# A change to a kernel

A Trainium2 kernel in Tile for eight cores. Each change is traced through the code before it is run; then its result is given, and at the end why.

## The inputs

From the reference program:

~~~python
D_MODEL = 1024
BATCH = 1
SEQ = 256
DEPTH = 1
HG_HEADS = 4
HG_DK = 128
HG_DV = 128
HG_KEY_WIDTH = HG_HEADS * HG_DK
HG_WIDTH = HG_HEADS * HG_DV
HG_CHUNK = 64
MB_HEADS = 8
MB_DH = 64
MB_WIDTH = MB_HEADS * MB_DH
MB_BLOCK = 256
MB_TOPK = 3
MB_QCHUNK = 16
REL_BUCKETS = 32
REL_MAX_DIST = 128
N_GROUPS = 4
EXPERTS_PER_GROUP = 8
N_EXPERTS = N_GROUPS * EXPERTS_PER_GROUP
TOP_K = 2
EXPERT_HIDDEN = 512
MOE_BLOCK = 128
DN_ALPHA = (2.0 * DEPTH) ** 0.25
DN_BETA = (8.0 * DEPTH) ** -0.25
NORM_EPS = 1e-5
IN_SIZES = (HG_KEY_WIDTH, HG_KEY_WIDTH, HG_WIDTH, HG_WIDTH, MB_WIDTH, MB_WIDTH, MB_WIDTH, D_MODEL, D_MODEL)
IN_COLS = sum(IN_SIZES)
kernel_name = 'hybrid_hgrn2_moba_hmoe_block'
_drawn_inputs = setup_float32
def setup_float32(seed: int = 0) -> dict:
    key = jax.random.key(0)
    ks = jax.random.split(key, 20)
    f32 = jnp.float32
    L = DEPTH
    def normal(k, shape, std):
        return jax.random.normal(k, shape, f32) * std
    col_scale = jnp.concatenate([jnp.full((n,), s, f32) for n, s in
                                 zip(IN_SIZES, (1.0, 1.0, DN_BETA, 1.0, 1.0, 1.0, DN_BETA, 1.0, 1.0))])
    return {
        'x': normal(ks[0], (BATCH, SEQ, D_MODEL), 1.0),
        'w_in': normal(ks[1], (L, D_MODEL, IN_COLS), D_MODEL ** -0.5) * col_scale,
        'b_in': normal(ks[2], (L, IN_COLS), 0.02),
        'lb_logits': normal(ks[3], (L + 1, HG_KEY_WIDTH), 0.5),
        'hg_norm_g': 1.0 + normal(ks[4], (L, HG_WIDTH), 0.1),
        'rel_bias': normal(ks[5], (REL_BUCKETS, MB_HEADS), 0.5),
        'w_proj_a': normal(ks[6], (L, HG_WIDTH, D_MODEL), DN_BETA * HG_WIDTH ** -0.5),
        'w_proj_b': normal(ks[7], (L, MB_WIDTH, D_MODEL), DN_BETA * MB_WIDTH ** -0.5),
        'w_out': normal(ks[8], (L, D_MODEL, D_MODEL), DN_BETA * D_MODEL ** -0.5),
        'ln1_g': 1.0 + normal(ks[9], (L, D_MODEL), 0.1),
        'ln1_b': normal(ks[10], (L, D_MODEL), 0.02),
        'w_group': normal(ks[11], (L, D_MODEL, N_GROUPS), D_MODEL ** -0.5),
        'b_group': normal(ks[12], (L, N_GROUPS), 0.01),
        'w_expert': normal(ks[13], (L, D_MODEL, N_EXPERTS), D_MODEL ** -0.5),
        'b_expert': normal(ks[14], (L, N_EXPERTS), 0.01),
        'w_gate_up': normal(ks[15], (L, N_EXPERTS, D_MODEL, 2 * EXPERT_HIDDEN), D_MODEL ** -0.5),
        'w_down': normal(ks[16], (L, N_EXPERTS, EXPERT_HIDDEN, D_MODEL), DN_BETA * EXPERT_HIDDEN ** -0.5),
        'ln2_g': 1.0 + normal(ks[17], (L, D_MODEL), 0.1),
        'ln2_b': normal(ks[18], (L, D_MODEL), 0.02),
    }
def setup_float32(seed=0):
    import zlib
    import numpy as np
    out = dict(_drawn_inputs(seed))
    spreads = {}
    factors = {'b_in': 4.448,
     'lb_logits': 6.653,
     'hg_norm_g': 3.82,
     'rel_bias': 4.593,
     'b_group': 15.424,
     'b_expert': 22.48,
     'ln2_b': 2.925}
    for name, (base, spread) in spreads.items():
        noise = np.random.default_rng([zlib.crc32(name.encode()), seed]).standard_normal(out[name].shape)
        drawn = base * np.exp(spread * noise) if base else spread * noise
        out[name] = __import__('jax').numpy.asarray(drawn.astype(out[name].dtype))
    for name, factor in factors.items():
        out[name] = (out[name] * factor).astype(out[name].dtype)
    return out
def setup_inputs():
    return {k: jnp.asarray(v).astype(jnp.bfloat16) for k, v in setup_float32(0).items()}
~~~

## The kernel

This version passes the check below. Parts that the changes do not touch are left out, as marked.

~~~python
import contextlib
import math
import ml_dtypes
import numpy as np
import concourse.bass as bass
from concourse import mybir
BF = mybir.dt.bfloat16
F32 = mybir.dt.float32
ALU = mybir.AluOpType
ACTF = mybir.ActivationFunctionType
AX = mybir.AxisListType
ALPHA = 2.0 ** 0.25
EPS = 1e-5
LEVELS = (64, 32, 16, 8, 4, 2, 1)
CAP = 64
DEPTH = 4
N0, N1, N2, N3 = 6, 7, 4, 3
N4 = 48 - N0 - N1 - N2 - N3
GROUPS = [list(range(8))]
def input_shard_spec():
    A = ("core_a", "core_b", "hbm")
    return {
        "w_gate_up": (None, A, None, None),
        "w_down": (None, A, None, None),
        "w_out": (None, A, None),
        "w_proj_a": (None, None, A),
        "w_proj_b": (None, None, A),
    }
def _bucket(d):
    if d < 16:
        return d
    v = np.float32(np.log(np.float32(d) / np.float32(16))) / np.float32(math.log(128 / 16)) * np.float32(16)
    return min(16 + int(np.float32(v)), 31)
def _tables():
    cols, off = [], {}
    def put(name, arr):
        off[name] = sum(c.shape[1] for c in cols)
        cols.append(arr.reshape(128, -1).astype(np.float32))
    mk = np.zeros((32, 6, 32))
    for l, h in enumerate(LEVELS[2:]):
        for s in range(32):
            for t in range(32):
# ... lines 43 to 45 left out
    put("mask", np.tile(mk.reshape(32, 192), (4, 1)))
# ... lines 47 to 58 left out
    for i in range(384):
        if i >= 128:
            oh[_bucket(i - 128), i] = 1
        else:
            oh[32, i] = -1e30
    put("oh", oh[:, ::-1])
# ... lines 65 to 67 left out
    put("rows", rw)
    return np.concatenate(cols, 1).astype(ml_dtypes.bfloat16), off
def kernel(tc, ins, outs):
    nc = tc.nc
    out = outs[0]
    V, S, G, T, Q = nc.vector, nc.scalar, nc.gpsimd, nc.tensor, nc.sync
    tab, off = _tables()
    NT = tab.shape[1]
    tab_d = nc.inline_tensor(tab, name="k_tab")
    SYNC = mybir.DependencyInfo(mybir.DependencyClass.Sync, mybir.DependencyReason.DATA)
    def dep(a, b, why):
        tc.add_manual_dep(a.ins, b.ins.name, SYNC, reason=why)
    with (
        tc.tile_pool(name="w", bufs=1) as wp,
        tc.tile_pool(name="s", bufs=1) as sp,
        tc.tile_pool(name="ps", bufs=8, space=bass.MemoryType.PSUM) as pp,
        tc.tile_pool(name="dr", bufs=1, space=bass.MemoryType.DRAM) as dp,
    ):
        def sb(name, shape, dt=F32, tag=None):
            return sp.tile(shape, dt, name=name, tag=tag or name)
        def psf(name):
            return pp.tile([128, 512], F32, name=name, tag="ps")
        def psb(name):
            return pp.tile([128, 1024], BF, name=name, tag="ps")
        with contextlib.ExitStack() as ctx:
            hgA = sb("hgA", [128, 8, 128], BF)
            mbA = sb("mbA", [128, 4, 256], BF)
            p1r = sb("p1r", [128, 2, 1024], BF)
            x1n = sb("x1n", [128, 8, 256], BF)
            cA = sb("cA", [128, 2, 32])
            p2r = sb("p2r", [128, 2, 1024], BF)
            x2n = sb("x2n", [128, 8, 256], BF)
            recvs = [hgA, mbA, p1r, x1n, cA, p2r, x2n]
            ctx.enter_context(tc.manual_schedule())
            cc = ctx.enter_context(tc.collective(replica_groups=GROUPS, shared_outs=[r[:] for r in recvs], sems=10))
            se = cc.sems
            def xchg(k, dst, src, **kw):
                inc = cc.remote_dma_broadcast_einops(dst, src, remote_sem=se[k], **kw)
                cc.wait_inc(se[k], inc, acquire=[dst])
            S.preload_act_table_set("natural_log_exp_and_others")
            x = sb("x", [128, 2, 1024], BF)
            cst = sb("cst", [128, NT], BF)
            wi = wp.tile([128, 8, 960], BF, name="wi")
            bi = sb("bi", [1, 960], BF)
            ones = sb("ones", [128, 512], BF)
            xsrc = ins["x"][0].rearrange("(a p) d -> p a d", p=128)
            win = ins["w_in"][0]
            loads = []
            def paced(o, i, lag=3):
                c = Q.dma_start(out=o, in_=i)
                if len(loads) >= lag:
                    dep(c, loads[-lag], "keep the queues short")
                loads.append(c)
            def load_t(eng, name, w):
                eng.dma_start(out=cst[:, off[name] : off[name] + w], in_=tab_d[:, off[name] : off[name] + w])
            wgu = wp.tile([128, 4, 8, 1024], BF, name="wgu")
            rows = wgu[0:1, 3].rearrange("o k n -> o (k n)")
# ... lines 125 to 142 left out
            V.tensor_scalar(mown[:, 7], tms[:], 0.0, None, ALU.is_ge)
            for l, h in enumerate(LEVELS):
                c_ = mown[:, 7].rearrange("p (n w) -> p n w", w=2 * h)
                V.tensor_tensor(out=mown[:, l].rearrange("p (n w) -> p n w", w=2 * h), in0=c_, in1=c_[:, :, h - 1 : h].broadcast_to([128, 64 // h, 2 * h]), op=ALU.not_equal)
# ... lines 147 to 161 left out
            boff = {"q": 0, "f": 128, "i": 256, "g": 384, "mq": 512, "mk": 576, "v": 640, "ga": 704, "gb": 832}
            def load_w(name):
                p0, n, base = segs[name]
                paced(wi[:, :, p0 : p0 + n], win[:, bass.ds(base, n)].rearrange("(k p) n -> p k n", p=128))
# ... lines 166 to 170 left out
            G.memset(nhalf[:], -0.5)
            epsr = sb("epsr", [128, 2])
            G.memset(epsr[:, 0:1], 0.0)
            G.memset(epsr[:, 1:2], EPS)
            par = sb("par", [128, 2])
            G.iota(par[:], pattern=[[1, 2]], base=0, channel_multiplier=0, allow_small_or_imprecise_dtypes=True)
            onef = sb("onef", [1, 128])
            G.memset(onef[:], 1.0)
            lnr = sb("lnr", [8, 4, 256], BF)
            for n, nm_ in enumerate(("ln1_g", "ln1_b", "ln2_g", "ln2_b")):
                ap0 = ins[nm_][0:1, :]
                G.dma_start(out=lnr[:, n, :], in_=bass.AP(ap0.tensor, ap0.offset, [[0, 2], [256, 4], [1, 256]]))
# ... lines 183 to 197 left out
            wpa = wp.tile([128, 4, 128], BF, name="wpa")
            wpb = wp.tile([128, 4, 128], BF, name="wpb")
            wo = wp.tile([128, 1024], BF, name="wo")
# ... lines 201 to 203 left out
            wd = wp.tile([128, 4, 4, 1024], BF, name="wd")
            chunks, parts = [], []
            def part_gu(e):
                gu = ins["w_gate_up"][0, e].rearrange("(k p) n -> p k n", p=128)
                for c in range(8):
                    parts.append((wgu[:, e, c], gu[:, c]))
            def part_dn(e, k, n_):
                parts.append((wd[:, e, k, n_], ins["w_down"][0, e].rearrange("(k p) n -> p k n", p=128)[:, k, n_]))
            for e in range(4):
                part_gu(e)
                for c in range(4 if e < 2 else 0):
                    part_dn(e, c, slice(0, 1024))
            for hf in range(2):
                for k in range(2):
                    for e in (2, 3):
                        part_dn(e, slice(2 * k, 2 * k + 2), slice(hf * 512, hf * 512 + 512))
            def stream(n, after=None):
                for i in range(n):
                    o, s_ = parts[len(chunks)]
                    c = Q.dma_start(out=o, in_=s_)
                    if i == 0 and after is not None:
                        dep(c, after, "leave the queues to the exchange")
                    prev = (loads + chunks)[-DEPTH]
                    dep(c, prev, "pace the weight stream")
                    chunks.append(c)
            stream(N0)
            jf = sb("jf", [128, 1])
            def warm(n):
                pw = psf("pwm")
                for _ in range(n):
                    T.matmul(pw[:], lhsT=ones[:, 0:128], rhs=ones[:], start=True, stop=True)
            warm(4)
            xT = sb("xT", [128, 8, 256], BF)
            def x_t(a):
                for kh in range(2):
                    pt_ = psb("xtp")
                    for k in range(4):
                        kk_ = 4 * kh + k
                        T.transpose(pt_[:, k * 128 : (k + 1) * 128], x[:, a, kk_ * 128 : (kk_ + 1) * 128], ident)
                    eng = V.tensor_copy if kh == 0 else S.copy
                    eng(xT[:, 4 * kh : 4 * kh + 4, a * 128 : (a + 1) * 128], pt_[:, 0:512].rearrange("p (k t) -> p k t", k=4))
            x_t(0)
            lbd = sb("lbd1", [1, 2, 128])
            l0 = lbr[:, bass.ds(hv * 128, 128)]
            l1 = lbr[:, bass.ds(hv * 128 + 512, 128)]
            V.tensor_tensor(out=lbd[:, 0], in0=l1, in1=l0, op=ALU.subtract)
            V.tensor_tensor(out=lbd[:, 1], in0=l0, in1=l1, op=ALU.subtract)
            V.tensor_scalar(lbd[:], lbd[:], 40.0, None, ALU.min)
            rbt = sb("rbt", [33, 1], BF)
# ... lines 253 to 255 left out
            V.tensor_copy(xO[:], xT[:, :, bass.ds((pv % 2) * 128, 128)])
            for b0, r0, n_, w_, d_ in ((0, 0, 4, 128, hv * 128), (512, 2048, 3, 64, pv * 64), (704, 3584, 2, 128, pv * 128)):
                src_ = bir[:, r0 : r0 + n_ * (512 if r0 < 3584 else 1024)].rearrange("o (s n) -> o s n", s=n_)
                V.tensor_copy(bi[0:1, b0 : b0 + n_ * w_].rearrange("o (s n) -> o s n", s=n_), src_[:, :, bass.ds(d_, w_)])
            V.tensor_copy(jf[:], par[:, bass.ds(pv % 2, 1)])
            ngr = sb("ngr", [1, 128], BF)
            V.tensor_copy(ngr[:], ngr_[:, bass.ds(hv * 128, 128)])
            def proj_tok(o, lhs, name):
                p0, n, _ = segs[name]
                for k in range(8):
                    T.matmul(o, lhsT=lhs[:, k], rhs=wi[:, k, p0 : p0 + n], start=(k == 0), stop=False)
                T.matmul(o, lhsT=ones[0:1, 0:128], rhs=bi[0:1, boff[name] : boff[name] + n], start=False, stop=True)
            def proj_col(o, rhs, name, ntok):
                p0, n, _ = segs[name]
                for k in range(8):
                    T.matmul(o, lhsT=wi[:, k, p0 : p0 + n], rhs=rhs[:, k], start=(k == 0), stop=False)
                T.matmul(o, lhsT=bi[0:1, boff[name] : boff[name] + n], rhs=ones[0:1, 0:ntok], start=False, stop=True)
            x0 = xT[:, :, 0:128]
            x1_ = xT[:, :, 128:256]
            def b2(ap, n):
                return ap.unsqueeze(1).broadcast_to([ap.shape[0], n, ap.shape[1]])
            def fl(ap):
                return ap.rearrange("p a b -> p (a b)")
            BIGE = float(2.0**62)
# ... lines 280 to 336 left out
            S.activation(eq[:], eq[:], ACTF.Ln, bias=1.0)
            S.activation(eq[:], eq[:], ACTF.Exp, scale=-1.0)
            kb = sb("kb", [128, 2, 128], BF)
            V.tensor_tensor(out=kb[:], in0=ef[:], in1=rf[:], op=ALU.mult)
# ... lines 341 to 344 left out
            E = sb("E", [128, 9, 128], BF)
            QE = sb("QE", [128, 8, 128], BF)
            KE = sb("KE", [128, 7, 128], BF)
            for hlf in (1, 0):
                pe = psf("pe")
                for src, st in ((lhi, True), (llo, False)):
                    T.matmul(pe[:], lhsT=src[:, 0], rhs=fl(mown[:, 4 * hlf : 4 * hlf + 4]), start=st, stop=not st)
                S.activation(fl(E[:, 4 * hlf : 4 * hlf + 4]), pe[:], ACTF.Exp)
                if hlf:
                    pk = psb("pk")
# ... lines 355 to 358 left out
            pe = psf("pe")
            for src, st in ((lhi, True), (llo, False)):
                T.matmul(pe[:, 0:128], lhsT=src[:, 1], rhs=mprev[:], start=st, stop=not st)
            S.activation(E[:, 8], pe[:, 0:128], ACTF.Exp)
            proj_col(pm[0:64, 256:512], xT, "mk", 256)
            V.tensor_tensor(out=QE[:, 4:8], in0=E[:, 4:8], in1=b2(qT[:], 4), op=ALU.mult)
# ... lines 365 to 367 left out
            KP = sb("KP", [128, 128], BF)
# ... lines 369 to 371 left out
            S.mul(mq[:], pm[0:64, 0:256], 0.125)
            S.copy(mk[:], pm[0:64, 256:512])
            pS = psf("pS")
            for b in range(4):
                sl = slice(32 * b, 32 * b + 32)
                for l in range(6):
                    kl = KE[:, 2 + l, sl] if l < 5 else kT[:, 0, sl]
                    ql = QE[:, 2 + l, sl] if l < 5 else qT[:, sl]
                    T.matmul(pS[sl, l * 32 : l * 32 + 32], lhsT=kl, rhs=ql, start=True, stop=True, tile_position=(0, 32 * b))
            pA = psf("pA")
            T.matmul(pA[:, 0:128], lhsT=KP[:], rhs=QE[:, 7], start=True, stop=True)
# ... lines 383 to 385 left out
            pz = psf("pz")
            T.matmul(pz[:, 0:128], lhsT=mq[:, 0:128], rhs=mk[:, 0:128], start=True, stop=False)
            T.matmul(pz[:, 0:128], lhsT=ident, rhs=tb[:, 128:256], start=False, stop=True)
            T.matmul(pz[:, 128:384], lhsT=mq[:, 128:256], rhs=mk[:], start=True, stop=False)
            T.matmul(pz[:, 128:384], lhsT=ident, rhs=tb[:], start=False, stop=True)
            pi = psf("pi")
            proj_tok(pi[:, 0:128], xO, "i")
# ... lines 393 to 402 left out
            S.mul(APv[:], pA[:, 0:128], jf[:])
            S.copy(Asb[0:64, 64:128], pA[0:64, 192:256])
            S.copy(Asb[0:32, 32:64], pA[0:32, 160:192])
            S.copy(Asb[64:96, 96:128], pA[64:96, 224:256])
            for b in range(4):
                sl = slice(32 * b, 32 * b + 32)
                S.copy(Asb[sl, sl], AsT[sl])
            pb = sb("pb", [128, 384], BF)
            rsum = sb("rsum", [128, 2])
            S.activation(pb[:, 0:128], pz[:, 0:128], ACTF.Exp, bias=nm[:, 0:1], accum_out=rsum[:, 0:1])
            S.activation(pb[:, 128:384], pz[:, 128:384], ACTF.Exp, bias=nm[:, 1:2], accum_out=rsum[:, 1:2])
            rr = sb("rr", [128, 2])
            V.reciprocal(rr[:], rsum[:])
# ... lines 416 to 418 left out
            vi = sb("vi", [128, 2, 128], BF)
            S.copy(fl(vi[:]), pi[:, 0:256])
            pv_ = psf("pv")
            proj_tok(pv_[:, 0:64], x0, "v")
# ... lines 423 to 425 left out
            eg = sb("eg", [128, 128])
            S.activation(eg[:], pg[:, 0:128], ACTF.Exp, scale=-1.0)
            po = psf("po")
            T.matmul(po[:, 0:128], lhsT=APv[:], rhs=vi[:, 1], start=True, stop=False)
            T.matmul(po[:, 0:128], lhsT=Asb[:], rhs=vi[:, 0], start=False, stop=True)
            junk = sb("junk", [128, 128])
            ss = sb("ss", [128, 1])
            S.activation(junk[:], po[:, 0:128], ACTF.Square, accum_out=ss[:])
            V.tensor_scalar(eg[:], eg[:], BIGE, None, ALU.min)
            S.activation(eg[:], eg[:], ACTF.Ln, bias=1.0)
            S.activation(eg[:], eg[:], ACTF.Exp, scale=-1.0)
            V.tensor_scalar(ss[:], ss[:], 128 * EPS, None, ALU.add)
            G.tensor_tensor(out=rs_[:], in0=ss[:], in1=nhalf[:], op=ALU.pow)
# ... lines 439 to 444 left out
            V.scalar_tensor_tensor(out=on[:], in0=po[:, 0:128], scalar=rs_[:], in1=gg[:], op0=ALU.mult, op1=ALU.mult)
            def tanh_half(o, i):
                S.activation(o, i, ACTF.Tanh, scale=0.5)
            sg = []
            def gate(nmg):
                pgt = psf("pgt")
                proj_col(pgt[:, 0:256], xT, nmg, 256)
                t = sb("sg_" + nmg, [128, 256])
                tanh_half(t[:], pgt[:, 0:256])
                sg.append(t)
# ... lines 455 to 461 left out
            T.matmul(pmo[0:64, 0:128], lhsT=mv[:, 0], rhs=pT[:, 0:128], start=True, stop=True)
            T.matmul(pmo[0:64, 128:256], lhsT=mv[:, 0], rhs=pT[:, 128:256], start=True, stop=False)
            T.matmul(pmo[0:64, 128:256], lhsT=mv[:, 1], rhs=pT[:, 256:384], start=False, stop=True)
            mo_ = sb("mo_", [64, 256], BF)
            mo_i = V.tensor_copy(mo_[:], pmo[0:64, 0:256])
# ... lines 467 to 473 left out
            cw = sb("cw", [32, 32])
            x2b = sb("x2b", [128, 256], BF)
            lnp = sb("lnp", [128, 4, 256], BF)
            xa = sb("xa", [128, 256], F32, "tl")
            xah = sb("xah", [128, 256], BF)
            xal = sb("xal", [128, 256], BF)
            def layer_norm(n, src, hi, lo):
                pss, pst = [psf("pl") for _ in range(2)], psf("pst")
                st, mv_ = (sb("ln%d%s" % (n, c), [128, w]) for c, w in (("s", 2), ("m", 4)))
                jk, jd = sb("ln%dj" % n, [128, 256], F32, "lnjk"), sb("ln%dd" % n, [128, 256], F32, "lnjd")
                for ps in pss:
                    T.matmul(ps[:, 0:256], lhsT=ident, rhs=hi, start=True, stop=False, skip_group_check=True)
                    T.matmul(ps[:, 0:256], lhsT=ident, rhs=lo, start=False, stop=False, skip_group_check=True)
                for qh in range(2):
                    for ps in pss:
                        for ql in range(2):
                            for a in range(2):
                                c0 = (2 * qh + ql) * 256
                                b0 = 64 * a + 32 * qh
                                T.matmul(ps[b0 : b0 + 32, 0:256], lhsT=cst[:, off["sel"] + 32 * ql : off["sel"] + 32 * ql + 32],
                                         rhs=src[:, a, c0 : c0 + 256], start=False, stop=(ql == 1), tile_position=(0, b0), skip_group_check=True)
                v = pss[1][:, 0:256]
                S.activation(jk[:], pss[0][:, 0:256], ACTF.Square, accum_out=st[:, 1:2])
                V.tensor_scalar(jd[:], v, 1.0, 0.0, ALU.mult, ALU.add, accum_out=st[:, 0:1])
                T.matmul(pst[:, 0:2], lhsT=seltok[:], rhs=st[:], start=True, stop=True)
                V.tensor_copy(mv_[:, 0:2], pst[:, 0:2])
                V.scalar_tensor_tensor(out=mv_[:, 2:3], in0=mv_[:, 0:1], scalar=mv_[:, 0:1], in1=mv_[:, 1:2], op0=ALU.mult, op1=ALU.subtract, reverse1=True)
                S.activation(mv_[:, 3:4], mv_[:, 2:3], ACTF.Sqrt, bias=epsr[:, 1:2])
                V.scalar_tensor_tensor(out=jd[:], in0=v, scalar=mv_[:, 0:1], in1=lnp[:, n], op0=ALU.subtract, op1=ALU.mult)
                V.reciprocal(mv_[:, 3:4], mv_[:, 3:4])
                return jd[:], mv_[:, 3:4]
            xchg(1, mbA[:], mo_[:], repeat="R (j p) f -> S (R p) j f", sizes={"p": 16})
            xchg(0, hgA[:], hg[:], repeat="R p f -> S p R f")
            G.tensor_scalar(xa[:], xs[:], ALPHA, None, ALU.mult)
            G.tensor_copy(xah[:], xa[:])
            G.tensor_tensor(out=xal[:], in0=xa[:], in1=xah[:], op=ALU.subtract)
            stream(N1, mo_i)
            pya = psf("pya")
            for h in range(4):
                T.matmul(pya[:, 0:256], lhsT=wpa[:, h], rhs=hgA[:, 2 * h : 2 * h + 2].rearrange("p a b -> p (a b)"), start=(h == 0), stop=(h == 3))
            pyb = psf("pyb")
            for h in range(4):
                T.matmul(pyb[:, 0:256], lhsT=wpb[:, h], rhs=mbA[:, h], start=(h == 0), stop=(h == 3))
            u1 = sb("u1", [128, 256], F32, "lf")
            u2 = sb("u2", [128, 256])
            ub = sb("ub", [128, 256], BF)
            for a in range(2):
                c = slice(128 * a, 128 * a + 128)
                V.scalar_tensor_tensor(out=u1[:, c], in0=sg[0][:, c], scalar=1.0, in1=pya[:, c], op0=ALU.add, op1=ALU.mult)
                V.scalar_tensor_tensor(out=u2[:, c], in0=sg[1][:, c], scalar=1.0, in1=pyb[:, c], op0=ALU.add, op1=ALU.mult)
                V.tensor_tensor(out=ub[:, c], in0=u1[:, c], in1=u2[:, c], op=ALU.add)
            for h in range(2):
                plr = psf("plr")
                T.matmul(plr[:], lhsT=cst[0:8, off["rows"] : off["rows"] + 128], rhs=lnr[:, 2 * h : 2 * h + 2].rearrange("p a b -> p (a b)"), start=True, stop=True)
                V.tensor_copy(lnp[:, 2 * h : 2 * h + 2].rearrange("p a b -> p (a b)"), plr[:])
            for hf in range(2):
                for a in range(2):
                    po2 = psf("po2")
                    T.matmul(po2[:], lhsT=ub[:, a * 128 : (a + 1) * 128], rhs=wo[:, hf * 512 : hf * 512 + 512], start=True, stop=True)
                    o_p1 = p1[:, a, hf * 512 : hf * 512 + 512]
                    if a == 0:
                        S.mul(o_p1, po2[:], 0.5)
                    else:
                        p1_i = V.tensor_scalar(o_p1, po2[:], 0.5, None, ALU.mult)
                h = slice(hf * 512, hf * 512 + 512)
                xchg((2, 3)[hf], p1r[:, :, h], p1[:, :, h], rearrange="R (S p) a f -> S (R p) a f")
            stream(N2, p1_i)
            S.preload_act_table_set("sqrt_and_others")
            t1, r1 = layer_norm(0, p1r, xah[:], xal[:])
            x1_i = V.scalar_tensor_tensor(out=x1b[:], in0=t1, scalar=r1, in1=lnp[:, 1], op0=ALU.mult, op1=ALU.add)
            xchg(4, x1n[:], x1b[:], repeat="R (b p) f -> S (R p) b f", sizes={"p": 16})
            stream(N3, x1_i)
            x1f = sb("x1f", [128, 256], F32, "ef")
            V.scalar_tensor_tensor(out=x1f[:], in0=t1, scalar=r1, in1=lnp[:, 1], op0=ALU.mult, op1=ALU.add)
            S.preload_act_table_set("natural_log_exp_and_others")
            px = psb("px")
            for hf in range(2):
                T.transpose(px[:, hf * 128 : hf * 128 + 128], x1b[:].rearrange("p (t h) -> p h t", h=2)[:, hf], ident)
            xt1 = sb("xt1", [128, 4, 2, 2, 16], BF)
            S.copy(xt1[:], px[:, 0:256].rearrange("p (h a q t) -> p q h a t", h=2, a=2, q=4))
            plg = psf("plg")
            for q in range(4):
                for hf in range(2):
                    T.matmul(plg[0:32, 0:36], lhsT=xt1[:, q, hf].rearrange("p a t -> p (a t)"), rhs=wr[:, q, hf], start=(q == 0 and hf == 0), stop=False)
            T.matmul(plg[0:32, 0:36], lhsT=ones[0:1, 0:32], rhs=br[:], start=False, stop=True)
            lg = plg[0:32, 0:36]
            warm(8)
            rt = sb("rt", [32, 8])
            V.tensor_reduce(out=rt[:, 1:2], in_=lg[:, 0:4], axis=AX.X, op=ALU.max, negate=True)
            ge = sb("ge", [32, 4])
            S.activation(ge[:], lg[:, 0:4], ACTF.Exp, bias=rt[:, 1:2], accum_out=rt[:, 2:3])
            gm = sb("gm", [32, 4])
            V.tensor_scalar(gm[:], lg[:, 0:4], rt[:, 1:2], 0.0, ALU.add, ALU.is_lt)
            em = sb("em", [32, 4, 8])
            V.scalar_tensor_tensor(out=em[:], in0=gm[:].unsqueeze(2).broadcast_to([32, 4, 8]), scalar=-1e30, in1=lg[:, 4:36].rearrange("p (g e) -> p g e", g=4), op0=ALU.mult, op1=ALU.add)
            m8 = sb("m8", [32, 8])
            emf = em[:].rearrange("p g e -> p (g e)")
            V.max(out=m8[:], in_=emf)
            V.tensor_scalar(rt[:, 3:4], m8[:, 0:1], -1.0, None, ALU.mult)
            ee = sb("ee", [32, 32])
            S.activation(ee[:], emf, ACTF.Exp, bias=rt[:, 3:4])
            nu = sb("nu", [32, 32])
            V.scalar_tensor_tensor(out=nu[:], in0=emf, scalar=m8[:, 1:2], in1=ee[:], op0=ALU.is_ge, op1=ALU.mult, accum_out=rt[:, 4:5])
            V.tensor_tensor(out=rt[:, 5:6], in0=rt[:, 4:5], in1=rt[:, 2:3], op=ALU.mult)
            V.reciprocal(rt[:, 6:7], rt[:, 5:6])
            cw_i = V.tensor_scalar(cw[:], nu[:], rt[:, 6:7], None, ALU.mult)
            xchg(5, cA[:], cw[:], repeat="R (a p) e -> S (R p) a e", sizes={"p": 16})
            xc = sb("xc", [128, 256], F32, "rf")
            G.tensor_scalar(xc[:], x1f[:], ALPHA, None, ALU.mult)
            xch = sb("xch", [128, 256], BF)
            xcl = sb("xcl", [128, 256], BF)
            G.tensor_copy(xch[:], xc[:])
            G.tensor_tensor(out=xcl[:], in0=xc[:], in1=xch[:], op=ALU.subtract)
            stream(N4, cw_i)
            S.preload_act_table_set("silu_and_others")
            cm = sb("cm", [128, 2, 4])
            V.tensor_copy(cm[:], cA[:, :, bass.ds(pv * 4, 4)])
            slb = sb("slb", [128, 8], BF)
            cmf = cm[:].rearrange("p a e -> p (a e)")
            V.tensor_scalar(slb[:], cmf, 0.0, None, ALU.is_gt)
            pp_ = psf("pp_")
            lt = ltri[:]
            T.matmul(pp_[:, 0:4], lhsT=lt, rhs=slb[:, 0:4], start=True, stop=True)
            T.matmul(pp_[:, 4:8], lhsT=lt, rhs=slb[:, 4:8], start=True, stop=False)
            T.matmul(pp_[:, 4:8], lhsT=ones[:, 0:128], rhs=slb[:, 0:4], start=False, stop=True)
            pcn = psf("pcn")
            for a in range(2):
                T.matmul(pcn[:, 0:4], lhsT=ones[:, 0:128], rhs=slb[:, 4 * a : 4 * a + 4], start=(a == 0), stop=(a == 1))
            pos_ = sb("pos_", [128, 8])
            V.scalar_tensor_tensor(out=pos_[:], in0=slb[:], scalar=-1000.0, in1=pp_[:, 0:8], op0=ALU.mult, op1=ALU.add)
            P = sb("P", [128, 8, CAP], BF)
            V.tensor_tensor(out=P[:], in0=iota[:].unsqueeze(1).broadcast_to([128, 8, CAP]), in1=pos_[:].unsqueeze(2).broadcast_to([128, 8, CAP]), op=ALU.is_equal)
            most = sb("most", [128, 1], mybir.dt.int32)
            V.tensor_reduce(out=most[:], in_=pcn[:, 0:4], axis=AX.X, op=ALU.max)
            PW = sb("PW", [128, 8, CAP], BF, "E")
            G.tensor_tensor(out=PW[:], in0=P[:], in1=cmf.unsqueeze(2).broadcast_to([128, 8, CAP]), op=ALU.mult)
            xg = sb("xg", [128, 8, 4 * CAP], BF, "xT")
            x1v = x1n[:].rearrange("p b f -> p (b f)")
            for d2 in range(4):
                pgx = psf("pgx")
                for d in (2 * d2, 2 * d2 + 1):
                    for a in range(2):
                        T.matmul(pgx[:, (d % 2) * 256 : (d % 2) * 256 + 256], lhsT=x1v[:, a * 1024 + d * 128 : a * 1024 + d * 128 + 128],
                                 rhs=P[:, 4 * a : 4 * a + 4].rearrange("p e c -> p (e c)"), start=(a == 0), stop=(a == 1))
                eng = S.copy if d2 % 2 else V.tensor_copy
                eng(xg[:, 2 * d2 : 2 * d2 + 2].rearrange("p a b -> p (a b)"), pgx[:])
            ppw = psb("ppw")
            for sh in range(2):
                for a in range(2):
                    T.transpose(ppw[:, (2 * sh + a) * 128 : (2 * sh + a + 1) * 128], PW[:, 4 * a + 2 * sh : 4 * a + 2 * sh + 2].rearrange("p e c -> p (e c)"), ident)
            pwT = sb("pwT", [128, 4, 128], BF, "KE")
            V.tensor_copy(pwT[:].rearrange("p a b -> p (a b)"), ppw[:, 0:512])
            p2 = sb("p2", [128, 2, 1024], BF, "p12")
            ysb = sb("ysb", [128, 2, 1024], BF, "x")
            ht = sb("ht", [128, 4, 4, CAP], BF, "QE")
            def gate_up(e, fill=0):
                pgu = psf("pgu")
                for k in range(8):
                    for m in range(8):
                        T.matmul(pgu[:, m * 64 : m * 64 + 64], lhsT=wgu[:, e, k, m * 128 : m * 128 + 128], rhs=xg[:, k, e * 64 : e * 64 + 64], start=(k == 0 and m == 0), stop=(k == 7), skip_group_check=True)
                    if fill and k >= 4:
                        warm(fill)
                sl = sb("sl%d" % e, [128, 256], F32, ("lbd", "lbB", "L1", "L2")[e])
                S.activation(sl[:], pgu[:, 0:256], ACTF.Silu)
                V.tensor_tensor(out=ht[:, e].rearrange("p a b -> p (a b)"), in0=pgu[:, 256:512], in1=sl[:], op=ALU.mult)
            def down(py, e, hf, kts=range(4)):
                b0 = 64 * (e % 2)
                for kt in kts:
                    T.matmul(py[b0 : b0 + 64, :], lhsT=ht[:, e, kt], rhs=wd[:, e, kt, hf * 512 : hf * 512 + 512], start=(kt == 0), stop=(kt == 3), tile_position=(0, b0))
            def ycopy(py, sh, hf):
                eng = S.copy if hf == 0 else V.tensor_copy
                eng(ysb[:, sh, hf * 512 : hf * 512 + 512], py[:])
            def more(e, pos2, fa, fb):
                wi2 = wp.tile([128, 7680], BF, name="wi2", tag="wi")
                xg2, ht2 = wi2[:, 0:512], wi2[:, 512:768]
                P2, PW2 = (wi2[:, c : c + 128].rearrange("p (a c) -> p a c", a=2) for c in (768, 896))
                h2, ysb2 = wi2[0:64, 1024:1536], wi2[0:64, 1536:2560]
                pwT2 = wi2[0:64, 2560:2816]
                sl2 = sb("more_s", [64, 512], F32, "mown")
                pe_ = sb("more_p", [128, 2, 2])
                V.tensor_copy(pe_[:, 0], pos2[:].rearrange("p (a e) -> p e a", a=2)[:, bass.ds(e, 1)])
                V.tensor_copy(pe_[:, 1], cm[:].rearrange("p a e -> p e a")[:, bass.ds(e, 1)])
                V.tensor_tensor(out=P2, in0=iota[:].unsqueeze(1).broadcast_to([128, 2, CAP]), in1=pe_[:, 0].unsqueeze(2).broadcast_to([128, 2, CAP]), op=ALU.is_equal)
                V.tensor_tensor(out=PW2, in0=P2, in1=pe_[:, 1].unsqueeze(2).broadcast_to([128, 2, CAP]), op=ALU.mult)
                for a in range(2):
                    T.matmul(fb[0:64, a * 128 : a * 128 + 128], lhsT=PW2[:, a], rhs=ident, start=True, stop=True)
                V.tensor_copy(pwT2, fb[0:64, 0:256])
                for d in range(8):
                    for a in range(2):
                        T.matmul(fa[:, d * 64 : d * 64 + 64], lhsT=x1v[:, a * 1024 + d * 128 : a * 1024 + d * 128 + 128], rhs=P2[:, a], start=(a == 0), stop=(a == 1))
                V.tensor_copy(xg2, fa[:])
                gu = wgu[:].rearrange("p e k n -> p e (k n)")
                dn = wd[:].rearrange("p e k n -> p e (k n)")
                for o, c in ((fa, 0), (fb, 512)):
                    for k in range(8):
                        T.matmul(o[0:64, :], lhsT=xg2[:, k * 64 : k * 64 + 64], rhs=gu[:, bass.ds(e, 1), k * 1024 + c : k * 1024 + c + 512][:, 0], start=(k == 0), stop=(k == 7))
                S.activation(sl2[:], fa[0:64, :], ACTF.Silu)
                V.tensor_tensor(out=h2, in0=fb[0:64, :], in1=sl2[:], op=ALU.mult)
                for k in range(4):
                    T.matmul(fa[:, k * 64 : k * 64 + 64], lhsT=h2[:, k * 128 : k * 128 + 128], rhs=ident[0:64, 0:64], start=True, stop=True)
                V.tensor_copy(ht2, fa[:, 0:256])
                for hf, o in enumerate((fa, fb)):
                    for k in range(4):
                        T.matmul(o[0:64, :], lhsT=ht2[:, k * 64 : k * 64 + 64], rhs=dn[:, bass.ds(e, 1), k * 1024 + hf * 512 : k * 1024 + hf * 512 + 512][:, 0], start=(k == 0), stop=(k == 3))
                    V.tensor_copy(ysb2[:, hf * 512 : hf * 512 + 512], o[0:64, :])
                for i in range(4):
                    T.matmul(pcs[i][:], lhsT=pwT2[:, i // 2 * 128 : i // 2 * 128 + 128], rhs=ysb2[:, i % 2 * 512 : i % 2 * 512 + 512], start=False, stop=False)
            gate_up(0)
            gate_up(1)
            for hf in range(2):
                py = psf("py")
                for k in range(4):
                    for e in (0, 1):
                        down(py, e, hf, kts=(k,))
                ycopy(py, 0, hf)
            gate_up(2)
            pcs = [psf("pc") for _ in range(4)]
            for i in range(4):
                T.matmul(pcs[i][:], lhsT=pwT[:, i // 2], rhs=ysb[:, 0, i % 2 * 512 : i % 2 * 512 + 512], start=True, stop=False)
            n_most = nc.values_load(most[0:1, 0:1], min_val=0, max_val=256)
            with tc.If(n_most > CAP):
                fa, fb = psf("fa"), psf("fb")
                pos2 = sb("pos2", [128, 8])
                V.tensor_copy(pos2[:], pos_[:])
                with tc.For_i(CAP, n_most, CAP):
                    V.tensor_scalar(pos2[:], pos2[:], -float(CAP), None, ALU.add)
                    with tc.For_i(0, 4) as e:
                        more(e, pos2, fa, fb)
            gate_up(3)
            S.preload_act_table_set("sqrt_and_others")
            for hf in range(2):
                h = slice(hf * 512, hf * 512 + 512)
                py = psf("py")
                for k in range(4):
                    for e in (2, 3):
                        down(py, e, hf, kts=(k,))
                ycopy(py, 1, hf)
                for a in range(2):
                    T.matmul(pcs[2 * a + hf][:], lhsT=pwT[:, 2 + a], rhs=ysb[:, 1, h], start=False, stop=True)
                    eng = S.copy if a == 0 else V.tensor_copy
                    eng(p2[:, a, h], pcs[2 * a + hf][:])
                xchg((6, 7)[hf], p2r[:, :, h], p2[:, :, h], rearrange="R (S p) a f -> S (R p) a f")
            t2, r2 = layer_norm(2, p2r, xch[:], xcl[:])
            for a in range(2):
                h = slice(64 * a, 64 * a + 64)
                V.scalar_tensor_tensor(out=x2b[h], in0=t2[h], scalar=r2[h], in1=lnp[h, 3], op0=ALU.mult, op1=ALU.add)
                xchg((8, 9)[a], x2n[:, 4 * a : 4 * a + 4], x2b[h], repeat="R (b p) f -> S (R p) b f", sizes={"p": 16})
        for a in range(2):
            (Q, S)[a].dma_start(out=out[0, a * 128 : (a + 1) * 128, :], in_=x2n[:, 4 * a : 4 * a + 4].rearrange("p q f -> p (q f)"))
~~~

## The check

Each version is built for the chip and then run in the instruction-level simulator with its race detector on. The run must end, and the outputs must be finite and agree with the reference within bounds. A version can fail by a data race, a semaphore race, a deadlock, NaN or inf, wrong values, a read of memory that it has not written, or a refusal by the build. The simulator fills memory that was never written with NaN and refuses most reads of bytes that still belong to an earlier tile. Tile gives a tile its slot at its first write; tiles of one tag take their slots in the order in which the code first writes them, while other ready work may be reordered; a deadlock over slots is found when the kernel is built.

## Change 1, to the kernel above

~~~diff
--- before.py
+++ after.py
@@ -14,7 +14,7 @@
 LEVELS = (64, 32, 16, 8, 4, 2, 1)
 CAP = 64
 DEPTH = 4
-N0, N1, N2, N3 = 6, 7, 4, 3
+N0, N1, N2, N3 = 6, 7, 5, 3
 N4 = 48 - N0 - N1 - N2 - N3
 GROUPS = [list(range(8))]
 def input_shard_spec():
@@ -99,7 +99,7 @@
             x2n = sb("x2n", [128, 8, 256], BF)
             recvs = [hgA, mbA, p1r, x1n, cA, p2r, x2n]
             ctx.enter_context(tc.manual_schedule())
-            cc = ctx.enter_context(tc.collective(replica_groups=GROUPS, shared_outs=[r[:] for r in recvs], sems=10))
+            cc = ctx.enter_context(tc.collective(replica_groups=GROUPS, shared_outs=[r[:] for r in recvs], sems=11))
             se = cc.sems
             def xchg(k, dst, src, **kw):
                 inc = cc.remote_dma_broadcast_einops(dst, src, remote_sem=se[k], **kw)
@@ -496,10 +496,9 @@
                 S.activation(jk[:], pss[0][:, 0:256], ACTF.Square, accum_out=st[:, 1:2])
                 V.tensor_scalar(jd[:], v, 1.0, 0.0, ALU.mult, ALU.add, accum_out=st[:, 0:1])
                 T.matmul(pst[:, 0:2], lhsT=seltok[:], rhs=st[:], start=True, stop=True)
-                V.tensor_copy(mv_[:, 0:2], pst[:, 0:2])
-                V.scalar_tensor_tensor(out=mv_[:, 2:3], in0=mv_[:, 0:1], scalar=mv_[:, 0:1], in1=mv_[:, 1:2], op0=ALU.mult, op1=ALU.subtract, reverse1=True)
-                S.activation(mv_[:, 3:4], mv_[:, 2:3], ACTF.Sqrt, bias=epsr[:, 1:2])
-                V.scalar_tensor_tensor(out=jd[:], in0=v, scalar=mv_[:, 0:1], in1=lnp[:, n], op0=ALU.subtract, op1=ALU.mult)
+                V.tensor_scalar(mv_[:, 2:3], pst[:, 0:1], pst[:, 0:1], pst[:, 1:2], ALU.mult, ALU.subtract)
+                S.activation(mv_[:, 3:4], mv_[:, 2:3], ACTF.Sqrt, bias=epsr[:, 1:2], scale=-1.0)
+                V.scalar_tensor_tensor(out=jd[:], in0=v, scalar=pst[:, 0:1], in1=lnp[:, n], op0=ALU.subtract, op1=ALU.mult)
                 V.reciprocal(mv_[:, 3:4], mv_[:, 3:4])
                 return jd[:], mv_[:, 3:4]
             xchg(1, mbA[:], mo_[:], repeat="R (j p) f -> S (R p) j f", sizes={"p": 16})
@@ -557,7 +556,7 @@
                     T.matmul(plg[0:32, 0:36], lhsT=xt1[:, q, hf].rearrange("p a t -> p (a t)"), rhs=wr[:, q, hf], start=(q == 0 and hf == 0), stop=False)
             T.matmul(plg[0:32, 0:36], lhsT=ones[0:1, 0:32], rhs=br[:], start=False, stop=True)
             lg = plg[0:32, 0:36]
-            warm(8)
+            warm(9)
             rt = sb("rt", [32, 8])
             V.tensor_reduce(out=rt[:, 1:2], in_=lg[:, 0:4], axis=AX.X, op=ALU.max, negate=True)
             ge = sb("ge", [32, 4])
@@ -599,6 +598,7 @@
             pcn = psf("pcn")
             for a in range(2):
                 T.matmul(pcn[:, 0:4], lhsT=ones[:, 0:128], rhs=slb[:, 4 * a : 4 * a + 4], start=(a == 0), stop=(a == 1))
+            warm(2)
             pos_ = sb("pos_", [128, 8])
             V.scalar_tensor_tensor(out=pos_[:], in0=slb[:], scalar=-1000.0, in1=pp_[:, 0:8], op0=ALU.mult, op1=ALU.add)
             P = sb("P", [128, 8, CAP], BF)
@@ -636,10 +636,10 @@
                 sl = sb("sl%d" % e, [128, 256], F32, ("lbd", "lbB", "L1", "L2")[e])
                 S.activation(sl[:], pgu[:, 0:256], ACTF.Silu)
                 V.tensor_tensor(out=ht[:, e].rearrange("p a b -> p (a b)"), in0=pgu[:, 256:512], in1=sl[:], op=ALU.mult)
-            def down(py, e, hf, kts=range(4)):
+            def down(py, e, c, w, kts=range(4)):
                 b0 = 64 * (e % 2)
                 for kt in kts:
-                    T.matmul(py[b0 : b0 + 64, :], lhsT=ht[:, e, kt], rhs=wd[:, e, kt, hf * 512 : hf * 512 + 512], start=(kt == 0), stop=(kt == 3), tile_position=(0, b0))
+                    T.matmul(py[b0 : b0 + 64, :], lhsT=ht[:, e, kt], rhs=wd[:, e, kt, c : c + w], start=(kt == 0), stop=(kt == 3), tile_position=(0, b0))
             def ycopy(py, sh, hf):
                 eng = S.copy if hf == 0 else V.tensor_copy
                 eng(ysb[:, sh, hf * 512 : hf * 512 + 512], py[:])
@@ -676,20 +676,24 @@
                     for k in range(4):
                         T.matmul(o[0:64, :], lhsT=ht2[:, k * 64 : k * 64 + 64], rhs=dn[:, bass.ds(e, 1), k * 1024 + hf * 512 : k * 1024 + hf * 512 + 512][:, 0], start=(k == 0), stop=(k == 3))
                     V.tensor_copy(ysb2[:, hf * 512 : hf * 512 + 512], o[0:64, :])
-                for i in range(4):
-                    T.matmul(pcs[i][:], lhsT=pwT2[:, i // 2 * 128 : i // 2 * 128 + 128], rhs=ysb2[:, i % 2 * 512 : i % 2 * 512 + 512], start=False, stop=False)
+                for a, c, w in cols:
+                    T.matmul(pcs[a, c, w], lhsT=pwT2[:, a * 128 : a * 128 + 128], rhs=ysb2[:, c : c + w], start=False, stop=False)
             gate_up(0)
             gate_up(1)
             for hf in range(2):
                 py = psf("py")
                 for k in range(4):
                     for e in (0, 1):
-                        down(py, e, hf, kts=(k,))
+                        down(py, e, hf * 512, 512, kts=(k,))
                 ycopy(py, 0, hf)
             gate_up(2)
-            pcs = [psf("pc") for _ in range(4)]
-            for i in range(4):
-                T.matmul(pcs[i][:], lhsT=pwT[:, i // 2], rhs=ysb[:, 0, i % 2 * 512 : i % 2 * 512 + 512], start=True, stop=False)
+            cols = [(a, c, w) for c, w in ((0, 512), (512, 256), (768, 256)) for a in range(2)]
+            pcs = {ac: psf("pc")[:, 0 : ac[2]] for ac in cols}
+            def combine(ac, sh, last):
+                a, c, w = ac
+                T.matmul(pcs[ac], lhsT=pwT[:, 2 * sh + a], rhs=ysb[:, sh, c : c + w], start=(sh == 0), stop=last)
+            for ac in cols:
+                combine(ac, 0, False)
             n_most = nc.values_load(most[0:1, 0:1], min_val=0, max_val=256)
             with tc.If(n_most > CAP):
                 fa, fb = psf("fa"), psf("fb")
@@ -702,21 +706,26 @@
             gate_up(3)
             S.preload_act_table_set("sqrt_and_others")
             for hf in range(2):
+                quarters = ((0, 512),) if hf == 0 else ((512, 256), (768, 256))
+                pys = [psf("py") for _ in quarters]
+                for k in range(4):
+                    for py, (c, w) in zip(pys, quarters):
+                        for e in (2, 3):
+                            down(py[:, 0:w], e, c, w, kts=(k,))
+                for i, (py, (c, w)) in enumerate(zip(pys, quarters)):
+                    (V.tensor_copy if i else S.copy)(ysb[:, 1, c : c + w], py[:, 0:w])
+                for c, w in quarters:
+                    for a in range(2):
+                        combine((a, c, w), 1, True)
+                        (V.tensor_copy if a else S.copy)(p2[:, a, c : c + w], pcs[a, c, w])
                 h = slice(hf * 512, hf * 512 + 512)
-                py = psf("py")
-                for k in range(4):
-                    for e in (2, 3):
-                        down(py, e, hf, kts=(k,))
-                ycopy(py, 1, hf)
-                for a in range(2):
-                    T.matmul(pcs[2 * a + hf][:], lhsT=pwT[:, 2 + a], rhs=ysb[:, 1, h], start=False, stop=True)
-                    eng = S.copy if a == 0 else V.tensor_copy
-                    eng(p2[:, a, h], pcs[2 * a + hf][:])
                 xchg((6, 7)[hf], p2r[:, :, h], p2[:, :, h], rearrange="R (S p) a f -> S (R p) a f")
             t2, r2 = layer_norm(2, p2r, xch[:], xcl[:])
-            for a in range(2):
-                h = slice(64 * a, 64 * a + 64)
+            last = ((8, 0, 4), (9, 4, 2), (10, 6, 2))
+            for k, b, n in last:
+                h = slice(16 * b, 16 * b + 16 * n)
                 V.scalar_tensor_tensor(out=x2b[h], in0=t2[h], scalar=r2[h], in1=lnp[h, 3], op0=ALU.mult, op1=ALU.add)
-                xchg((8, 9)[a], x2n[:, 4 * a : 4 * a + 4], x2b[h], repeat="R (b p) f -> S (R p) b f", sizes={"p": 16})
-        for a in range(2):
-            (Q, S)[a].dma_start(out=out[0, a * 128 : (a + 1) * 128, :], in_=x2n[:, 4 * a : 4 * a + 4].rearrange("p q f -> p (q f)"))
+                xchg(k, x2n[:, b : b + n], x2b[h], repeat="R (b p) f -> S (R p) b f", sizes={"p": 16})
+        for (k, b, n), eng in zip(last, (Q, S, Q)):
+            q = b % 4 * 256
+            eng.dma_start(out=out[0, b // 4 * 128 : b // 4 * 128 + 128, q : q + 256 * n], in_=x2n[:, b : b + n].rearrange("p q f -> p (q f)"))
~~~

### Trace

1. Hunks in order.
 - `N2` goes 4 to 5, so `N4` becomes 27.
 - `sems=11` adds one collective semaphore.
 - `layer_norm` drops the copy of `pst` into `mv_[:, 0:2]`, takes mean and square from PSUM, and flips a sign that `scale=-1.0` restores.
 - `warm(9)` and a new `warm(2)` use tag "ps".
 - `down` takes `c, w`.
 - `more` and the combine use six `pcs` keyed `(a, c, w)` instead of four.
 - The last `hf` splits into two 256-column parts.
 - The final normalisation, exchange 8 to 10 and the output DMA become three pieces.

2. Weight stream. Parts: 32 gate/up, 4+4 down pieces for experts 0 and 1, and 8 more, total 48. Calls issue 6, 7, 5, 3, 27 = 48, so `parts[len(chunks)]` ends at index 47. `rows` aliases `wgu[0:1, 3]`; could the extra early part hit it? Expert 0 takes indices 0 to 11, expert 1 takes 12 to 23, expert 2 24 to 31, expert 3 32 to 39. After `N3` the count is 21, so expert 3 still falls in the last call. The new part of the `N2` call is index 17, `wgu[:, 1, 5]`. Each `dep(c, prev)` names an earlier DMA and `after` an earlier instruction, so the edges form no cycle.

3. Normalisation arithmetic. `V.tensor_scalar(mv_[:, 2:3], pst[:, 0:1], pst[:, 0:1], pst[:, 1:2], ALU.mult, ALU.subtract)` gives m·m − E. `S.activation(..., ACTF.Sqrt, bias=epsr[:, 1:2], scale=-1.0)` forms E − m² + eps. The old form, with `reverse1=True`, gave E − m² and then added eps. The values match.

4. Are the new operands legal? The Trainium skill's PSUM page lets a VectorE instruction take one tensor input from PSUM and says pointer scalars do not count. The first instruction has tensor input `pst[:, 0:1]` and two fp32 pointer scalars, so the shared scalar dtype holds. The second has tensor `v` in PSUM, `lnp[:, n]` in SBUF and scalar `pst[:, 0:1]`. All start at partition 0. Output goes to SBUF in fp32.

5. Does anything still read `mv_[:, 0:2]`? The remaining reads are `mv_[:, 2:3]`, written by the tensor_scalar, and `mv_[:, 3:4]`, written by the Sqrt before `V.reciprocal`. The unwritten columns have no reader. `pst` lives longer, but its readers are VectorE alone after TensorE finishes, and Tile orders that read after write. The Sqrt reads only SBUF.

6. Warm-ups. `warm(2)` writes one `pwm` tile and nobody reads it; it is complete after its own matmuls. At that point `pp_` and `pcn` are awaiting VectorE, which needs nothing from `pwm`. Eight slots hold three such tiles, and `ones` is `[128, 512]`.

7. `down`. First loop: `down(py, e, hf * 512, 512, ...)` selects columns 0:512 and then 512:1024, as before. Last loop, `hf = 0`: `quarters = ((0, 512),)`, the old work. `hf = 1`: (512, 256) and (768, 256) into two `py` tiles. For each bank, experts 2 and 3 write partitions 0:64 and 64:128. `start=(kt == 0)` clears bits only in the written quadrants, so the second expert's start leaves the first one's sums alone. At k = 0, 2, 3 each group continues in its own quadrants and bank.

8. Six combine tiles. `cols` runs (0,0,512), (1,0,512), (0,512,256), (1,512,256), (0,768,256), (1,768,256). Every lookup, `pcs[ac]`, `pcs[a, c, w]` in `more`, and the final copies, uses these same tuples. Each is a separate bank with one `start=(sh == 0)`, so no zero region is shared. `pwT[:, 2 * sh + a]` gives 0, 1 for the first share and 2, 3 for the second, equal to the old `i // 2` and `2 + a`. In `more`, `a * 128` gives 0 and 128, as `i // 2 * 128` did. `cols` and `pcs` are bound before `more` is called.

9. Do eight slots suffice, or does a slot wait close a cycle? After `gate_up(2)`: six `pc` live. `fa, fb` in the If make exactly eight. The tiles that preceded them, `py` twice and `pgu` of expert 2, are finished by `ycopy`, the Silu and the VectorE multiply, all written before the If. No other "ps" tile is created inside `more`. After the If, `fa` and `fb` are free: `pgu` of expert 3 and `py` of `hf = 0` fill the two slots.

10. Then `hf = 1` asks for two `py`. By then the readers of `pgu` (Silu, multiply), of the first `py` (the S copy), and of the first two `pc` (the `p2` copies) all stand earlier in code order, leaving up to four slots. None depends on a later tile. `layer_norm` needs three after that, when the remaining `pc` and `py` readers also lie earlier. The count closes at eight, exactly full but without a cycle.

11. `ysb` and `p2`. Copies write 512:768 (S) and 768:1024 (V) of `ysb[:, 1]`; the combines then read those ranges. `p2[:, a, c:c+w]` is filled for both `a` and both parts before `xchg(7)` reads `p2[:, :, 512:1024]`. S and V read different banks, so no bank conflict.

12. Final pieces. `last`: (8,0,4) gives partitions 0:64, (9,4,2) gives 64:96, (10,6,2) gives 96:128. The SBUF operands of each VectorE instruction start in the same quadrant, and 32 partitions at 64 or 96 fill one quadrant. With `sizes={"p": 16}`, b is 4, 2, 2, matching `x2n[:, b:b+n]`. A 32-partition source with b = 2 has the same form as `cw` in exchange 5. While exchange 8 reads `x2b[0:64]`, VectorE writes 64:96; the ranges are disjoint.

13. Semaphores. Indices 0 to 10 each serve one exchange, and `sems=11` supplies exactly these. Each wait acquires its own slice of `x2n` and is on its own index, and because of the separate index no wait can be met by another piece's increments. The Trainium skill gives 256 semaphores per core; what the collective reserves is not printed.

14. Output. Piece 1: rows 0:128, columns 0:1024. Piece 2: `b = 4`, rows 128:256, columns 0:512. Piece 3: `b = 6`, `q = 512`, columns 512:1024. Shapes are 128 by 1024, 512, 512. The whole output is written once, from the acquired slices.

15. Forecast. No fault follows from the printed lines. The riskiest new access is the pair `fa, fb` beside six open `pc` banks; it closes because the multiply into `ht` of `gate_up(2)` and both `ycopy` calls free their banks before the If. Remaining doubt lies with the builder's treatment of a full PSUM pool around the If. A pass is expected.

Verdict before the run: it passes the check (chance of passing: 83 in 100).

### Result

The version passed the check.

## Why change 1 passed

A near version was refused by the build:

~~~text
ValueError: I-649: both tensor inputs of this Vector instruction are in PSUM, and the engine takes the second as zeros. Copy one of them to SBUF first
I-649 was traced at kernel.py:581
~~~

From that version to this one:

~~~diff
--- before.py
+++ after.py
@@ -497,6 +497,6 @@
                 V.tensor_scalar(jd[:], v, 1.0, 0.0, ALU.mult, ALU.add, accum_out=st[:, 0:1])
                 T.matmul(pst[:, 0:2], lhsT=seltok[:], rhs=st[:], start=True, stop=True)
-                V.scalar_tensor_tensor(out=mv_[:, 2:3], in0=pst[:, 0:1], scalar=pst[:, 0:1], in1=pst[:, 1:2], op0=ALU.mult, op1=ALU.subtract, reverse1=True)
-                S.activation(mv_[:, 3:4], mv_[:, 2:3], ACTF.Sqrt, bias=epsr[:, 1:2])
+                V.tensor_scalar(mv_[:, 2:3], pst[:, 0:1], pst[:, 0:1], pst[:, 1:2], ALU.mult, ALU.subtract)
+                S.activation(mv_[:, 3:4], mv_[:, 2:3], ACTF.Sqrt, bias=epsr[:, 1:2], scale=-1.0)
                 V.scalar_tensor_tensor(out=jd[:], in0=v, scalar=pst[:, 0:1], in1=lnp[:, n], op0=ALU.subtract, op1=ALU.mult)
                 V.reciprocal(mv_[:, 3:4], mv_[:, 3:4])
~~~

The near version broke at the variance in `layer_norm`, once the copy of `pst` to SBUF was dropped. The near version wrote it as `scalar_tensor_tensor` with `in0=pst[:, 0:1]` and `in1=pst[:, 1:2]`: two tensor inputs, both in PSUM. The build refused that with "both tensor inputs of this Vector instruction are in PSUM, and the engine takes the second as zeros". The PSUM page of the Trainium skill states the same rule and exempts pointer scalars.

The passing line is `V.tensor_scalar(mv_[:, 2:3], pst[:, 0:1], pst[:, 0:1], pst[:, 1:2], ALU.mult, ALU.subtract)`. Its only tensor input is `pst[:, 0:1]`; the mean and the mean square enter as fp32 pointer scalars. Without `reverse1=True` it yields m·m − E, and `scale=-1.0` in the Sqrt turns that into E − m·m before eps is added. The later `scalar_tensor_tensor` stays legal: `v` is in PSUM, but its `in1`, `lnp[:, n]`, is in SBUF.

The six `pc` banks plus `fa` and `fb` fill the eight slots exactly. They fit because the readers of the preceding `pgu` and `py` tiles are written before the `tc.If`.

On a chip. No chip run of this version is shown, and a pass in the simulator leaves that open.

The trace in hindsight. The forecast was right. Step 4 decided it, separating tensor inputs from pointer scalars; step 3 closed the sign. Step 7 is false in "At k = 0, 2, 3 each group continues": `start=(kt == 0)` opens each group at k = 0, and it continues at k = 1, 2 and 3; the conclusion about quadrants and banks stands. Step 13's count is true: slots 0 to 10 recount to eleven. The stream totals recount to 48 with index 17 as `wgu[:, 1, 5]`, the partition pieces to 64, 32 and 32, and the live banks at the If to eight. The run settles the doubt left in step 15, whether the build accepts a full PSUM pool around the If, and the doubt in step 13 about semaphores reserved by the collective. The cause rests on printed lines alone.

To carry over. When a change makes VectorE read PSUM directly instead of an SBUF copy, count each instruction's tensor inputs in PSUM, leaving out pointer scalars, and recheck the sign if the operand order changes.
